# A change to a kernel

A Trainium2 kernel in raw Bass. Each change is traced through the code before it is run; then its result is given, and at the end why.

## The inputs

From the reference program:

~~~python
D_MODEL = 1024
BATCH = 1
SEQ = 2048
DEPTH = 1
DEC_BATCH = 8
DEC_SEQ = 8
PAST_LEN = 2048
PAGE_SIZE = 128
D_MIX = D_MODEL
D_A = D_MIX // 2
HEAD_DIM_A = 64
N_HEADS_A = D_A // HEAD_DIM_A
DILATED_CONFIGS = ((128, 1), (512, 4), (2048, 16))
WINDOW_MAX = 2048
ATTN_BLOCK = 128
ATTN_SCALE = HEAD_DIM_A ** -0.5
NUM_BUCKETS = 32
REL_MAX_DIST = 2048
D_B = D_MIX - D_A
N_HEADS_B = 4
HEAD_V_B = D_B // N_HEADS_B
EXPAND_B = 128
D_F = N_HEADS_B * EXPAND_B
GLA_CHUNK = 64
IN_WIDTHS = (D_A, D_A, D_A, D_A, D_F, D_F, D_B, D_B)
D_IN = sum(IN_WIDTHS)
IN_SPLITS = [int(s) for s in np.cumsum(IN_WIDTHS)[:-1]]
ALPHA = (2.0 * DEPTH) ** 0.25
BETA = (8.0 * DEPTH) ** -0.25
NORM_EPS = 1e-5
kernel_name = "hymba_dilated_hgrn2_deepnorm_step"
_drawn_inputs = setup_inputs
def setup_inputs(seed: int = 0) -> dict:
    key = jax.random.key(seed)
    ks = jax.random.split(key, 12)
    win_buf = min(WINDOW_MAX, PAST_LEN)
    x_prompt = jax.random.normal(ks[0], (BATCH, SEQ, D_MODEL), jnp.float32)
    x_sample = jax.random.normal(ks[1], (DEC_BATCH, DEC_SEQ, D_MODEL), jnp.float32)
    cache_k = jax.random.normal(ks[2], (DEPTH, DEC_BATCH, win_buf, N_HEADS_A, HEAD_DIM_A), jnp.float32)
    cache_v = jax.random.normal(ks[3], (DEPTH, DEC_BATCH, win_buf, N_HEADS_A, HEAD_DIM_A), jnp.float32) * BETA
    state_hgrn = jax.random.normal(ks[4], (DEPTH, DEC_BATCH, N_HEADS_B, EXPAND_B, HEAD_V_B), jnp.float32) * 0.5
    col_scale = jnp.ones((D_IN,), jnp.float32)
    col_scale = col_scale.at[2 * D_A:3 * D_A].set(BETA)
    col_scale = col_scale.at[4 * D_A + 2 * D_F:4 * D_A + 2 * D_F + D_B].set(BETA)
    w_in = jax.random.normal(ks[5], (DEPTH, D_MODEL, D_IN), jnp.float32) * (D_MODEL ** -0.5) * col_scale
    w_out = jax.random.normal(ks[6], (DEPTH, D_MIX, D_MODEL), jnp.float32) * (D_MIX ** -0.5) * BETA
    rel_bias = jax.random.normal(ks[7], (NUM_BUCKETS, N_HEADS_A), jnp.float32) * 0.5
    lb_param = jax.random.normal(ks[8], (DEPTH + 1, D_F), jnp.float32) * 0.5
    hgrn_norm_g = 1.0 + 0.05 * jax.random.normal(ks[9], (DEPTH, HEAD_V_B), jnp.float32)
    ln_g = 1.0 + 0.05 * jax.random.normal(ks[10], (DEPTH, D_MODEL), jnp.float32)
    ln_b = 0.02 * jax.random.normal(ks[11], (DEPTH, D_MODEL), jnp.float32)
    return {"x_prompt": x_prompt, "x_sample": x_sample, "cache_k": cache_k, "cache_v": cache_v,
            "state_hgrn": state_hgrn, "w_in": w_in, "w_out": w_out, "rel_bias": rel_bias,
            "lb_param": lb_param, "hgrn_norm_g": hgrn_norm_g, "ln_g": ln_g, "ln_b": ln_b}
def setup_inputs(seed=0):
    import zlib
    import numpy as np
    out = dict(_drawn_inputs(seed))
    spreads = {}
    factors = {'rel_bias': 8.0, 'hgrn_norm_g': 4.879, 'ln_b': 2.835}
    for name, (base, spread) in spreads.items():
        noise = np.random.default_rng([zlib.crc32(name.encode()), seed]).standard_normal(out[name].shape)
        drawn = base * np.exp(spread * noise) if base else spread * noise
        out[name] = __import__('jax').numpy.asarray(drawn.astype(out[name].dtype))
    for name, factor in factors.items():
        out[name] = (out[name] * factor).astype(out[name].dtype)
    return out
~~~

## The kernel

This version passes the check below. Parts that the changes do not touch are left out, as marked.

~~~python
from contextlib import ExitStack
import numpy as np
import concourse.bass as bass
from concourse import mybir
F32 = mybir.dt.float32
F32R = mybir.dt.float32r
I32 = mybir.dt.int32
ALU = mybir.AluOpType
ACT = mybir.ActivationFunctionType
AX = mybir.AxisListType.X
P = 128
D = 1024
KD = D // P
T = 2048
NB, NT = 8, 8
TS = NB * NT
TT = T + TS
HA, DA = 8, 64
WA = HA * DA
NG = HA // 2
HB, DB = 4, 128
WB = HB * DB
WIN = 2048
DILS = (1, 4, 16)
NC = len(DILS)
BAND = 128
WROWS = WIN // (2 * NT)
BUCKETS, MAX_DIST = 32, 2048
SCALE = DA ** -0.5
ALPHA = 2.0 ** 0.25
# ... lines 31 to 35 left out
CH = 128
SEG = 512
NSEG = T // SEG
NCK = SEG // CH
PLEVELS = (1, 2, 4, 8, 16, 32, 64)
LEVELS = (4, 2, 1)
LB = 3 * BAND
# ... lines 43 to 82 left out
    def sb(name, shape, dt=F32):
        return ctx.enter_context(nc.sbuf_tensor(name, shape, dt))
# ... lines 85 to 90 left out
    b, (keys, old_keys, values, old_values) = n // 2, win
# ... lines 92 to 103 left out
        sb, ps, sem = region(ctx, nc)
# ... lines 105 to 190 left out
        sb, ps, sem = region(ctx, nc)
# ... lines 192 to 317 left out
def bias_vectors(ctx, nc, bank, rel_bias, expand, rep_p, rep_d):
    N = NC * LB + LD
    parts = [(x, min(512, N - x)) for x in range(0, N, 512)]
    sb, _, sem = region(ctx, nc)
# ... lines 322 to 350 left out
def hgrn_prompt(nc, projT, projN, lbT, level_masks, diag_mask, ident_d, o_b, state_out):
    NG2 = HB // 2
    ND = 2 * NG2
    NL = len(PLEVELS)
    NA = ND + NL * NG2
    NU = NL * NG2
    with ExitStack() as ctx:
        sb, ps, sem = region(ctx, nc)
# ... lines 359 to 362 left out
        ident = sb("ident3", [P, P])
# ... lines 364 to 368 left out
        S = sb("S", [P, 2, HB, DB])
        ost = sb("ost", [P, 2, NCK, WB])
        a_ps = ps("a_ps", [P, 3, 512])
        t_ps, o_ps, s_ps = ps("t_ps", [P, 512]), ps("o_ps", [P, 2, 512]), ps("s_ps", [P, 2, 512])
        qk_landed, v_landed, ost_free = ([sem(f"h_{n}{u}") for u in range(2)] for n in ("qk_landed", "v_landed", "ost_free"))
        const, state_kept = sem("h_const"), sem("state_kept")
        lbs, bounds, zeroed, lb_step = sem("h_lbs"), sem("h_bounds"), sem("h_zeroed"), sem("h_lb_step")
        fk_done, q1_done, a_done, upd_done, mask_done = (sem(f"h_{n}") for n in ("fk_done", "q1_done", "a_done", "upd_done", "mask_done"))
        k_upd = sem("h_k_upd")
        t_done, khn_done, ds_done, s_done, o_done, o_out = (
            sem(f"h_{n}") for n in ("t_done", "khn_done", "ds_done", "s_done", "o_done", "o_out"))
        TURN, DELTA, OUT = (0, 1, 2, 3), (4, 6, 8, 10), (5, 7, 9, 11)
        with nc.Block() as block:
            @block.sync
            def _(sp):
                for dst, src in ((lbp[:], lbT), (lmask[:], level_masks), (dmask[:], diag_mask), (ident[:], ident_d)):
                    sp.dma_start(dst, src).then_inc(const, 16)
                def load(s):
# ... lines 387 to 389 left out
                    sp.dma_start(sg[:, u], projT[12:16, :, t0:t0 + SEG].rearrange("h p t -> p h t")).then_inc(qk_landed[u], 16)
# ... lines 391 to 393 left out
                    sp.dma_start(q[:, u], projT[8:12, :, t0:t0 + SEG].rearrange("h p t -> p h t")).then_inc(qk_landed[u], 16)
                    if s >= 2:
                        sp.wait_ge(o_done, NCK * (s - 1))
                    sp.dma_start(v[:, u], projN[t0:t0 + SEG, 2 * WB:3 * WB].rearrange("(c p) v -> p c v", p=P)
                                 ).then_inc(v_landed[u], 16)
                def store(s):
                    u, t0 = s % 2, s * SEG
                    sp.wait_ge(o_out, NCK * (s + 1))
                    sp.dma_start(o_b[t0:t0 + SEG, :].rearrange("(c p) v -> p c v", p=P), ost[:, u]).then_inc(ost_free[u], 16)
# ... lines 403 to 416 left out
            def _(act):
                def decays(s):
# ... lines 419 to 423 left out
                    for h in range(HB):
                        nc.scalar.activation(kd[:, u, h], sg[:, u, h], ACT.Identity, bias=oml[:, h:h + 1], scale=noml[:, h:h + 1])
                        ins = nc.scalar.activation(fd[:, u, h], sg[:, u, h], ACT.Identity, bias=lb[:, h:h + 1], scale=oml[:, h:h + 1])
                    ins.then_inc(fk_done, 1)
                def outputs(s):
                    u = s % 2
                    for c in range(NCK):
# ... lines 431 to 433 left out
                        nc.scalar.activation(khn[:, u, c], t_ps[:], ACT.Copy).then_inc(khn_done, 1)
                    if s >= 2:
                        act.wait_ge(ost_free[u], 16 * (s // 2))
                    for c in range(NCK):
                        act.wait_ge(o_done, NCK * s + c + 1)
                        nc.scalar.activation(ost[:, u, c], o_ps[:, c % 2], ACT.Copy).then_inc(o_out, 1)
# ... lines 440 to 449 left out
            def _(pool):
                nc.gpsimd.memset(at[:], 0.0).then_inc(zeroed, 1)
            @block.vector
            def _(dve):
# ... lines 454 to 464 left out
                tt(lb[:], lbp[:, 0], lbm[:], ALU.mult).then_inc(lb_step, 1)
                dve.wait_ge(lb_step, 4)
                nc.vector.tensor_scalar(oml[:], lb[:], -1.0, 1.0, ALU.mult, ALU.add).then_inc(lb_step, 1)
                dve.wait_ge(lb_step, 5)
                nc.vector.tensor_scalar(noml[:], oml[:], -1.0, None, ALU.mult).then_inc(bounds, 1)
                nc.vector.memset(S[:, 0], 0.0).then_inc(s_done, 1)
                dve.wait_ge(zeroed, 1)
                def pair(tile, u, g, h):
                    return tile[:, u, 2 * g:2 * g + 2].rearrange("p h t -> p (h t)").rearrange("p (n two j) -> p n two j", two=2, j=h)
                def first_products(s):
# ... lines 475 to 477 left out
                    if s >= 2:
                        dve.wait_ge(o_done, NCK * (s - 1))
                    for g in range(NG2):
                        c = slice(2 * g, 2 * g + 2)
                        tt(qd[:, u, c], q[:, u, c], fd[:, u, c], ALU.mult).then_inc(q1_done, 1)
                def widen(s, n, g):
# ... lines 484 to 488 left out
                    tt(kv[:, :, 0], kv[:, :, 0], fv[:, :, 1, h - 1:h].to_broadcast([P, nb, h]), ALU.mult).then_inc(k_upd, 1)
                    dve.wait_ge(k_upd, NU * s + NG2 * n + g + 1)
                    tt(fv[:, :, 1, h - 1], fv[:, :, 1, h - 1], fv[:, :, 0, h - 1], ALU.mult).then_inc(upd_done, 1)
                def keep(s, j):
# ... lines 493 to 504 left out
                    src = a_ps[:, i % 3].rearrange("p (a n j) -> p a n j", n=nb, j=h)
                    m = lmask[:, n].rearrange("p (n j) -> p n j", j=h).unsqueeze(1).to_broadcast([P, NCK * 2, nb, h])
                    nc.vector.copy_predicated(dst, m, src).then_inc(mask_done, 1)
                def advance(s, c):
# ... lines 509 to 511 left out
                    if i >= 1:
                        dve.wait_ge(o_done, i)
                    for h in range(HB):
                        ins = nc.vector.scalar_tensor_tensor(
                            S[:, (i + 1) % 2, h], S[:, i % 2, h], fd[:, u, h, (c + 1) * CH - 1:(c + 1) * CH],
                            s_ps[:, i % 2, h * DB:(h + 1) * DB], ALU.mult, ALU.add)
                    ins.then_inc(s_done, 1)
                for s in range(NSEG):
                    first_products(s)
                    for j in range(NA):
# ... lines 522 to 524 left out
                        if s >= 2 and j == 0:
                            dve.wait_ge(o_done, NCK * (s - 1))
# ... lines 527 to 532 left out
            def _(pe):
                def score(s, j):
# ... lines 535 to 537 left out
                    if j < ND:
                        g, x = divmod(j, 2)
                        for a in range(4):
                            c, h = 2 * x + a // 2, 2 * g + a % 2
                            t0 = c * CH
                            mm = pe.matmul(a_ps[:, i % 3, a * CH:(a + 1) * CH], kd[:, u, h, t0:t0 + CH], q[:, u, h, t0:t0 + CH],
                                           start=True, stop=True)
                        mm.then_inc(a_done, 1)
# ... lines 546 to 548 left out
                    for a in range(2 * NCK):
                        c, h = a // 2, 2 * g + a % 2
                        t0, w = c * CH, PLEVELS[n]
                        late = qd[:, u, h, t0:t0 + CH].rearrange("p (n two j) -> p n two j", two=2, j=w)[:, :, 1, :]
                        mm = pe.matmul(a_ps[:, i % 3, a * CH // 2:(a + 1) * CH // 2].rearrange("p (n j) -> p n j", j=w),
                                       kd[:, u, h, t0:t0 + CH], late, start=True, stop=True)
                    mm.then_inc(a_done, 1)
                def turn_keys(s, c):
# ... lines 557 to 560 left out
                    for h in range(HB):
                        mm = pe.transpose(t_ps[:, h * P:(h + 1) * P], kd[:, u, h, c * CH:(c + 1) * CH], ident[:])
                    mm.then_inc(t_done, 1)
                def delta(s, c):
# ... lines 565 to 569 left out
                    for h in range(HB):
                        cols = slice(h * DB, (h + 1) * DB)
                        mm = pe.matmul(s_ps[:, i % 2, cols], khn[:, u, c, cols], v[:, u, c, cols], start=True, stop=True)
                    mm.then_inc(ds_done, 1)
                def read_out(s, c):
# ... lines 575 to 579 left out
                    for h in range(HB):
                        cols = slice(h * DB, (h + 1) * DB)
                        pe.matmul(o_ps[:, i % 2, cols], qd[:, u, h, c * CH:(c + 1) * CH], S[:, i % 2, h], start=True, stop=False)
                        mm = pe.matmul(o_ps[:, i % 2, cols], at[:, u, h // 2, 2 * c + h % 2], v[:, u, c, cols], start=False, stop=True)
                    mm.then_inc(o_done, 1)
# ... lines 585 to 602 left out
def hgrn_sample(ctx, nc, bank, bank_read, projT, projN, lbT, scan_mask, level_masks, row_mask, ident_d, state_in, o_b, state_out):
    N = HB * TS
    levels = [h for h in LEVELS if h < NT]
    NL = len(levels)
    flat = lambda ap: ap.rearrange("p h t -> p (h t)")
    sb, _, sem = region(ctx, nc)
    lbp, lbs_ = sb("s_lbp", [P, 2, HB]), sb("s_lbs", [P, 4, HB])
    reset, masks = sb("s_reset", [P, N]), sb("s_masks", [TS, NL + 1, TS], I32)
    rowm, ident = sb("s_rowm", [TS, NB]), sb("s_ident", [P, P])
# ... lines 612 to 618 left out
    t_ps, o_ps, s_ps = bank[0:TS, 1], bank[0:TS, 2], bank[:, 3:5]
    landed, stored, chain, act_done, a_done, took = (sem(f"s_{n}") for n in ("landed", "stored", "chain", "act_done", "a_done", "took"))
    t_done, khm_done, ds_done, s_done, o_done, mems = (sem(f"s_{n}") for n in ("t_done", "khm_done", "ds_done", "s_done", "o_done", "mems"))
    lvl = sem("s_lvl")
    def sync(sp):
        for dst, src in ((lbp[:], lbT), (reset[:], scan_mask), (masks[:], level_masks), (rowm[:], row_mask),
# ... lines 625 to 628 left out
            sp.dma_start(dst, src).then_inc(landed, 16)
# ... lines 630 to 638 left out
    def scalar(act):
# ... lines 640 to 642 left out
        for h in range(HB):
            ins = nc.scalar.activation(g[:, h], sg[:, h], ACT.Ln, bias=lbs_[:, 1, h:h + 1], scale=lbs_[:, 2, h:h + 1])
        ins.then_inc(act_done, 1)
# ... lines 646 to 655 left out
    def vector(dve):
        steps = [0]
        def then(ins, more=None):
            steps[0] += 1
            ins.then_inc(chain, 1)
# ... lines 661 to 679 left out
        for n in range(NL + 1):
            w, mid = (2 * levels[n], levels[n] - 1) if n < NL else (NT, NT - 1)
# ... lines 682 to 685 left out
            if n == NL:
                break
            then(tt(kl[:], k[:], ed[:], ALU.mult))
            then(tt(ql[:], q[:], ed[:], ALU.mult), took)
            dve.wait_ge(a_done, n + 1)
            then(nc.vector.copy_predicated(at[:], masks[:, n].unsqueeze(1).to_broadcast([TS, HB, TS]), a_ps))
        then(tt(kh[:], k[:], ed[:], ALU.mult), took)
        dve.wait_ge(a_done, NL + 1)
        then(nc.vector.copy_predicated(at[:], masks[:, NL].unsqueeze(1).to_broadcast([TS, HB, TS]), a_ps))
        then(tt(qe[:], q[:], eb[:], ALU.mult))
        for s in range(NB):
            c = slice(s * NT, (s + 1) * NT)
            ins = nc.vector.tensor_copy(qem[:, s, :, c], qe[:, :, c])
        ins.then_inc(khm_done, 1)
        dve.wait_ge(t_done, 1)
        then(nc.vector.tensor_copy(khn[:], t_ps))
        for s in range(NB):
            ins = nc.vector.tensor_scalar(khm[:, s], khn[:], rowm[:, s:s + 1], None, ALU.mult)
        ins.then_inc(khm_done, 1)
        dve.wait_ge(o_done, 1)
        then(nc.vector.tensor_copy(ost[:], o_ps), took)
        for s in range(NB):
            dve.wait_ge(ds_done, s + 1)
            for h in range(HB):
                e = s * NT + NT - 1
                ins = nc.vector.scalar_tensor_tensor(S0[:, s, h], S0[:, s, h], eb[:, h, e:e + 1],
                                                     s_ps[:, s % 2, h * DB:(h + 1) * DB], ALU.mult, ALU.add)
            ins.then_inc(s_done, 1)
    def tensor(pe):
        pe.wait_ge(*bank_read)
        for n in range(NL + 1):
            pe.wait_ge(took, n + 1)
            lhs, rhs = (kl, ql) if n < NL else (k, q)
            for h in range(HB):
                mm = pe.matmul(a_ps[:, h], lhs[:, h], rhs[:, h], start=True, stop=True)
            mm.then_inc(a_done, 1)
        for h in range(HB):
            mm = pe.transpose(t_ps[:, h * P:(h + 1) * P], kh[:, h], ident[:])
        mm.then_inc(t_done, 1)
        pe.wait_ge(khm_done, 1)
        for h in range(HB):
            o = o_ps[:, h * DB:(h + 1) * DB]
            for s in range(NB):
                pe.matmul(o, qem[:, s, h], S0[:, s, h], start=(s == 0), stop=False)
            mm = pe.matmul(o, at[:, h], v[:, h * DB:(h + 1) * DB], start=False, stop=True)
        mm.then_inc(o_done, 1)
        pe.wait_ge(khm_done, 2)
        for s in range(NB):
            if s >= 2:
                pe.wait_ge(s_done, s - 1)
            for h in range(HB):
                mm = pe.matmul(s_ps[:, s % 2, h * DB:(h + 1) * DB], khm[:, s, h * DB:(h + 1) * DB],
                               v[:, h * DB:(h + 1) * DB], start=True, stop=True)
            mm.then_inc(ds_done, 1)
    return dict(load=sync, store=store, gpsimd=gpsimd, scalar=scalar, vector=vector, tensor=tensor, read=(s_done, NB))
def attention_prompt(nc, projT, projN, rep_p, ident_d, partials):
# ... lines 742 to 764 left out
    with ExitStack() as ctx:
        sb, ps, sem = region(ctx, nc)
        ident = sb("a_ident", [P, P])
# ... lines 768 to 770 left out
        bias = sb("a_bias", [P, 2, 2, NC, 2 * P])
        prob = sb("a_prob", [P, 4, 2, 2 * P])
        probT = sb("a_probT", [P, 3, 4, P])
        stage = sb("a_stage", [P, 2, NBK, 2, OW])
        s_ps, t_ps, o_ps = ps("a_s_ps", [P, 3, 512]), ps("a_t_ps", [P, 3, 512]), ps("a_o_ps", [P, 2, 512])
# ... lines 776 to 781 left out
        bias_landed = [sem(f"a_bias_landed{u}") for u in range(2)]
        NLD = 6
        with nc.Block() as block:
            @block.sync
            def _(sp):
                sp.dma_start(ident[:], ident_d).then_inc(const, 16)
                sp.sem_inc(stage_free[0], 16)
                sp.sem_inc(stage_free[1], 16)
                def load_bias(g):
                    u = g % 2
                    L = HA * NC * LB
                    for x in range(2):
                        src = bass.AP(tensor=rep_p.tensor, offset=(2 * g + x) * NC * LB + P - 1,
                                      ap=[[L - 1, P], [LB, NC], [1, 2 * P]])
                        sp.dma_start(bias[:, u, x], src).then_inc(bias_landed[u], 16)
# ... lines 797 to 813 left out
                for g in range(NG):
                    for c, d in enumerate(DILS):
# ... lines 816 to 818 left out
                        src = stage[:, w].rearrange("p (r j) h w -> p r j (h w)", r=d)
                        if c == 1:
                            for j in range(NBK // d):
                                sp.dma_start(rows[:, :, j], src[:, :, j]).then_inc(stage_free[w], 16)
                        else:
                            a, b = (rows[:, 0], src[:, 0]) if d == 1 else (rows[:, :, 0], src[:, :, 0])
# ... lines 825 to 828 left out
                    if g + 2 < NG:
# ... lines 830 to 832 left out
                for w in range(2):
                    sp.wait_ge(stage_free[w], 16 + 64 * NC * NG // 2)
            @block.gpsimd
            def _(pool):
                def load(g, x, w):
                    for half in range(2):
                        pool.dma_start(raw[half * DA:(half + 1) * DA, w], projT[w * NG + g, x * DA:(x + 1) * DA, 0:T]
                                       ).then_inc(raw_landed[w], 16)
                with pool.Fori(0, NG // 2) as i:
                    for u in range(2):
                        g = 2 * i + u
                        load(g, 0, 0)
                        for x in range(2):
                            for w in range(2):
# ... lines 847 to 856 left out
                                if w == 0:
                                    r = slice(DA, P)
# ... lines 859 to 867 left out
            def _(dve):
# ... lines 869 to 871 left out
                with dve.Fori(0, NG // 2) as i:
                    for n in range(2 * NU + 3):
                        if n < 2 * NU:
                            u, c, x, b = unit(n)
                            w = stage_slot(u, c)
                            if n % NU == 0:
                                dve.wait_ge(bias_landed[u], 32 * (i + 1))
# ... lines 879 to 884 left out
                            for y in range(2):
                                m = P * block_keys(c, b + y)[2]
                                ins = nc.vector.tensor_tensor_reduce(
                                    prob[:, n % 4, y, 2 * P - m:], s_ps[:, n % 3, y * 2 * P + 2 * P - m:(y + 1) * 2 * P],
                                    bias[:, u, x, c, 2 * P - m:], -SCALE, 3e38, ALU.add, ALU.min,
                                    stage[:, w, b + y, x, DA + 1:DA + 2])
                            ins.then_inc(p_done, 1)
                        if n >= 3:
# ... lines 893 to 897 left out
                            nc.vector.tensor_copy(probT[:, m % 3].rearrange("p a k -> p (a k)")[:, 0:width],
                                                  t_ps[:, m % 3, 0:width]).then_inc(pt_done, 1)
            @block.scalar
            def _(act):
                with act.Fori(0, NG // 2) as i:
                    for n in range(2 * NU + 5):
                        if n < 2 * NU:
                            u, c, x, b = unit(n)
                            act.wait_ge(p_done, 2 * NU * i + n + 4)
                            for y in range(2):
                                m = P * block_keys(c, b + y)[2]
                                pr = prob[:, n % 4, y, 2 * P - m:]
                                st = stage[:, stage_slot(u, c), b + y, x]
                                ins = nc.scalar.activation(pr, pr, ACT.Exp, bias=st[:, DA + 1:DA + 2], scale=-1.0,
                                                           accum_out=st[:, DA:DA + 1])
                            ins.then_inc(e_done, 1)
                        m = n - 5
                        if m >= 0 and m % 4 == 3:
                            u, c, x, b = unit(m - 3)
                            act.wait_ge(pv_done, 2 * NU * i + m + 4)
                            nc.scalar.activation(stage[:, stage_slot(u, c), b:b + 8, x, 0:DA],
                                                 o_ps[:, (m // 4) % 2].rearrange("p (b d) -> p b d", d=DA),
                                                 ACT.Copy).then_inc(o_out, 1)
            @block.tensor
            def _(pe):
                def warm_up():
                    for _ in range(WARM):
                        pe.matmul(t_ps[:, 0, 0:P], ident[:], ident[:], start=True, stop=True)
# ... lines 926 to 929 left out
                with pe.Fori(0, NG // 2) as i:
# ... lines 931 to 933 left out
                    for n in range(2 * NU + 4):
                        if n < 2 * NU:
# ... lines 936 to 940 left out
                            for y in range(2):
                                q0, k0, m = block_keys(c, b + y)
                                ks = slice(k0, k0 + d * (m * P - 1) + 1, d)
                                for a, k2 in enumerate((khi, klo)):
                                    mm = pe.matmul(s_ps[:, n % 3, y * 2 * P + (2 - m) * P:(y + 1) * 2 * P],
                                                   q2[:, u, x, q0:q0 + d * (P - 1) + 1:d], k2[:, u, x, ks],
                                                   start=(a == 0), stop=(a == 1))
                            mm.then_inc(s_done, 1)
                        if 2 <= n < 2 * NU + 2:
                            m = n - 2
                            _, c, x, b = unit(m)
                            pe.wait_ge(e_done, 2 * NU * i + m + 1)
                            pe.wait_ge(pt_done, 2 * NU * i + m + 1)
                            for a, (y, _, place) in enumerate(tiles(c, b)):
                                mm = pe.transpose(t_ps[:, m % 3, a * P:(a + 1) * P],
                                                  prob[:, m % 4, y, place * P:(place + 1) * P], ident[:])
                            mm.then_inc(t_done, 1)
                        if n >= 4:
                            m = n - 4
                            u, c, x, b = unit(m)
                            if m % NU == 0:
                                pe.wait_ge(landed[u], 16 * NLD * (i + 1))
                            pe.wait_ge(pt_done, 2 * NU * i + m + 4)
                            if m % 4 == 0:
                                pe.wait_ge(o_out, 2 * NGRP * i + m // 4 + 1)
                            ts = tiles(c, b)
                            for a, (y, vt, _) in enumerate(ts):
                                col = (2 * (m % 4) + y) * DA
                                mm = pe.matmul(o_ps[:, (m // 4) % 2, col:col + DA], probT[:, m % 3, a],
                                               v[:, u, c, vt, x * DA:(x + 1) * DA],
                                               start=(a == 0 or ts[a - 1][0] != y),
                                               stop=(a == len(ts) - 1 or ts[a + 1][0] != y))
                            mm.then_inc(pv_done, 1)
def attention_sample(ctx, nc, bank, bank_read, repeated, projT, projN, cache_kT, cache_v, rep_d, ident_d, attn_s):
    FAR = WIN - 512
# ... lines 976 to 982 stand in the diff
    NKT = len(ktiles)
    NVL = 2 + NH // P
    sb, _, sem = region(ctx, nc)
    ident = sb("d_ident", [P, P])
    klow, khigh = sb("d_klow", [P, 2, NG, NL]), sb("d_khigh", [P, 2, NG, NH])
# ... lines 988 to 1000 stand in the diff
    e_done, r_done, t_done, pt_done, pv_done, o_done, turn_pe = (
        sem(f"d_{n}") for n in ("e_done", "r_done", "t_done", "pt_done", "pv_done", "o_done", "turn_pe"))
    def turns(eng, turn):
        with eng.Fori(0, NB // 2 - 1) as i:
            for u in range(2):
                turn(2 * i + u, i, u, 2)
        for u in range(2):
            turn(NB - 2 + u, NB // 2 - 1, u, 1 - u)
    def load_keys(sp, s):
        u, src = s % 2, cache_kT[s].rearrange("(g p) a m r -> p g a (m r)", p=P)
        sp.dma_start(klow[:, u], src[:, :, 0]).then_inc(k_landed[u], 16)
        sp.dma_start(khigh[:, u], src[:, :, 1, NL - NH:NL]).then_inc(k_landed[u], 16)
    def load_values(sp, s):
        u, src = s % 2, cache_v[s].rearrange("(m a r) d -> m a r d", a=2, r=NT)
        sp.dma_start(vlow[:, u], src[:, 0]).then_inc(v_landed[u], 16)
        for a in range(NH // P):
            m0 = FAR // (2 * NT) + a * P // NT
            sp.dma_start(vhigh[:, u, a], src[m0:m0 + P // NT, 1]).then_inc(v_landed[u], 16)
        sp.dma_start(vn[:, u], projN[T + s * NT:T + (s + 1) * NT, 0:WA]).then_inc(v_landed[u], 16)
    def load(sp):
        sp.dma_start(ident[:], ident_d).then_inc(const, 16)
        sp.dma_start(qs[:], projT[0:NG, :, T:TT].rearrange("g p t -> p g t")).then_inc(const, 16)
        sp.dma_start(ks[:], projT[NG:2 * NG, :, T:TT].rearrange("g p t -> p g t")).then_inc(const, 16)
        for s in range(2):
            load_keys(sp, s)
        for s in range(2):
            load_values(sp, s)
    def sync(sp):
        for s in range(NB):
            if s + 2 < NB:
                sp.wait_ge(qk_done, s + 1)
                load_keys(sp, s + 2)
                sp.wait_ge(pv_done, s + 3)
# ... lines 1034 to 1053 stand in the diff
            dve.wait_ge(qk_done, s + 1)
            dve.sem_inc(turn, 1)
            by = bias[:, 0:WIN].rearrange("p (m a r) -> p m a r", a=2, r=NT)
            cut = lambda ap: ap.rearrange("p (m r) -> p m r", r=NT)
            half, m0 = NL // 2, FAR // (2 * NT)
            parts = ((cut(prob[:, u, 0:half]), cut(s_ps[:, 0]), by[:, 0:WROWS // 2, 0]),
                     (cut(prob[:, u, half:NL]), cut(s_ps[:, 1]), by[:, WROWS // 2:, 0]),
                     (cut(prob[:, u, NL:NL + NH]), cut(s_ps[:, 2, 0:NH]), by[:, m0:, 1]),
                     (prob[:, u, NL + NH:], s_ps[:, 2, NH:NH + NT], bias[:, WIN:]))
            for n, (o, sc, bb) in enumerate(parts):
                ins = nc.vector.tensor_tensor_reduce(o, sc, bb, -SCALE, 3e38, ALU.add, ALU.min, mn[:, n:n + 1])
            ins.then_inc(min_done, 1)
            dve.wait_ge(min_done, s + 1)
            nc.vector.tensor_reduce(nm[:, u:u + 1], mn[:], AX, ALU.min).then_inc(nm_done, 1)
# ... lines 1068 to 1074 stand in the diff
        dve.wait_ge(bias_landed, 16 * HA)
        scores(0, 0)
        def turn_of(s, i, u, ahead):
            if ahead >= 1:
                scores(s + 1, 1 - u)
            if ahead >= 2:
                queries(s + 2, u)
            dve.wait_ge(e_done, s + 1)
            nc.vector.reciprocal(den[:, u:u + 1], den[:, u:u + 1]).then_inc(r_done, 1)
            dve.wait_ge(r_done, s + 1)
            dve.wait_ge(out_free[u], 16 * HA * (i + 1))
            dve.wait_ge(pv_done, s + 3)
            dve.sem_inc(turn, 1)
            nc.vector.tensor_scalar(out[:, u], o_ps[:, u], den[:, u:u + 1], None, ALU.mult).then_inc(o_done, 1)
# ... lines 1089 to 1097 stand in the diff
                                 accum_out=den[:, u:u + 1]).then_inc(e_done, 1)
# ... lines 1099 to 1108 stand in the diff
        exponentials(0, 0)
        turns(act, turn_of)
    def tensor(pe):
# ... lines 1112 to 1122 stand in the diff
        pe.sem_inc(pv_done, 2)
        pe.wait_ge(const, 16 * 3)
        pe.wait_ge(*bank_read)
        scores(0, 0, 0)
        def turn_of(s, i, u, ahead):
            pe.wait_ge(e_done, s + 1)
# ... lines 1129 to 1136 stand in the diff
                scores(s + 1, i + u, 1 - u)
            pe.wait_ge(pt_done, s + 2)
            pe.wait_ge(o_done, s + 1)
# ... lines 1140 to 1152 stand in the diff
        attn = attention_sample(ctx, nc, bank, hgrn["read"], bias["repeated"], projT, projN, a["cache_kT"], a["cache_v"],
                                rep_d, a["ident"], attn_s)
        with nc.Block() as block:
            @block.sync
            def _(sp):
                bias["load"](sp)
                hgrn["load"](sp)
                bias["repeat"](sp)
                attn["load"](sp)
                hgrn["store"](sp)
                attn["sync"](sp)
            @block.gpsimd
            def _(pool):
                hgrn["gpsimd"](pool)
                attn["gpsimd"](pool)
            @block.scalar
            def _(act):
                hgrn["scalar"](act)
                attn["scalar"](act)
            @block.vector
            def _(dve):
                bias["vector"](dve)
                hgrn["vector"](dve)
                attn["vector"](dve)
            @block.tensor
            def _(pe):
                bias["tensor"](pe)
                hgrn["tensor"](pe)
                attn["tensor"](pe)
def merge_and_project(nc, x_all, partials, attn_s, projN, o_b, w_o, norm_g, ln_g, ln_b, ident_d, y, copied):
    NTL = T // P
    H = 512
    NALL = NTL + 1
    rows_in = [P] * NTL + [TS]
    with ExitStack() as ctx:
        sb, ps, sem = region(ctx, nc)
        ident = sb("m_ident", [P, P])
# ... lines 1190 to 1194 left out
        pt = sb("m_part", [P, 2, NC, HA, OW])
        gate, ob = sb("m_gate", [P, 2, 2, H]), sb("m_ob", [P, 2, H])
        mn, wexp, wd, dsum = sb("m_mn", [P, HA]), sb("m_wexp", [P, NC, HA]), sb("m_wd", [P, NC, HA]), sb("m_dsum", [P, HA])
# ... lines 1198 to 1204 left out
        t_ps, z_ps = ps("m_t_ps", [P, 2, 2, H]), ps("m_z_ps", [P, 2, 2, H])
# ... lines 1206 to 1215 left out
        with nc.Block() as block:
            @block.sync
            def _(sp):
                def load(t):
# ... lines 1220 to 1225 left out
                    sp.dma_start(gate[0:n, u, 1], projN[rows, 3 * WA:4 * WA]).then_inc(landed[u], 16)
                    sp.dma_start(gate[0:n, u, 0], projN[rows, WA:2 * WA]).then_inc(landed[u], 16)
# ... lines 1228 to 1235 left out
                sp.dma_start(ident[:], ident_d).then_inc(const, 16)
# ... lines 1237 to 1240 left out
                for dst, src in ((lgb[:], ln_g), (lbb[:], ln_b)):
                    sp.dma_start(dst, src[0:1, :].to_broadcast([P, D])).then_inc(const, 16)
# ... lines 1243 to 1259 left out
            def _(act):
                def squares(t):
# ... lines 1262 to 1265 left out
                    for h in range(HB):
                        ins = nc.scalar.activation(sq[0:n, u, h], ob[0:n, u, h * DB:(h + 1) * DB], ACT.Square,
                                                   scale=DB ** -0.5, accum_out=ms[0:n, u, h:h + 1])
                    ins.then_inc(sq_done, 1)
# ... lines 1270 to 1272 left out
                def split_weights(k):
                    act.wait_ge(w_landed[k], 16)
                    nc.scalar.activation(whi[:, k], wraw[:, k], ACT.Copy).then_inc(w_hi, 1)
                def round_mix(t):
# ... lines 1277 to 1282 left out
                    tp = t_ps[:, u].rearrange("p g (k n) -> p g k n", k=4)
                    nc.scalar.activation(mhi[:, u, 0:4, 0:n], tp[:, 0, :, 0:n], ACT.Copy)
                    nc.scalar.activation(mhi[:, u, 4:8, 0:n], tp[:, 1, :, 0:n], ACT.Copy,
# ... lines 1286 to 1324 left out
            def _(dve):
                tt, stt = nc.vector.tensor_tensor, nc.vector.scalar_tensor_tensor
                AS = 8
                def combine(t):
# ... lines 1329 to 1332 left out
                    if not sample:
                        nmx = pt[r, u, :, :, DA + 1]
                        tt(mn[r], nmx[:, 0], nmx[:, 1], ALU.min).then_inc(mn_done, 1)
                        dve.wait_ge(mn_done, 2 * t + 1)
                        tt(mn[r], mn[r], nmx[:, 2], ALU.min).then_inc(mn_done, 1)
                        dve.wait_ge(mn_done, 2 * t + 2)
                        tt(wd[r], mn[r].unsqueeze(1).to_broadcast([n, NC, HA]), nmx, ALU.subtract).then_inc(d_done, 1)
# ... lines 1340 to 1342 left out
                    for h in range(HB):
                        c = slice(h * DB, (h + 1) * DB)
                        last = stt(mix[r, u, H + h * DB:H + (h + 1) * DB], ob[r, u, c], rs[r, u, h:h + 1], gate[r, u, 1, c],
                                   ALU.mult, ALU.mult)
                    a = mix[r, u, 0:H]
                    if sample:
                        tt(a, mixa[r], gate[r, u, 0], ALU.mult).then_inc(mix_done, 1)
                        return
                    dve.wait_ge(wexp_done, t + 1)
                    tt(wd[r], wexp[r], pt[r, u, :, :, DA], ALU.mult).then_inc(a_step, 1)
# ... lines 1353 to 1359 left out
                    tt(wexp[r], wexp[r], dsum[r].unsqueeze(1).to_broadcast([n, NC, HA]), ALU.mult).then_inc(a_step, 1)
                    dve.wait_ge(a_step, AS * t + 5)
                    po = pt[r, u].rearrange("p c h w -> p (c h) w")[:, :, 0:DA]
                    wv = wexp[r].rearrange("p c h -> p (c h)").unsqueeze(2).to_broadcast([n, NC * HA, DA])
                    tt(po, po, wv, ALU.mult).then_inc(a_step, 1)
                    dve.wait_ge(a_step, AS * t + 6)
                    av = a.rearrange("p (h d) -> p h d", h=HA)
                    tt(av, pt[r, u, 0, :, 0:DA], pt[r, u, 1, :, 0:DA], ALU.add).then_inc(a_step, 1)
                    dve.wait_ge(a_step, AS * t + 7)
                    tt(av, av, pt[r, u, 2, :, 0:DA], ALU.add).then_inc(a_step, 1)
                    dve.wait_ge(a_step, AS * t + 8)
                    tt(a, a, gate[r, u, 0], ALU.mult).then_inc(mix_done, 1)
                def residual(t):
# ... lines 1373 to 1376 left out
                    for g in range(2):
                        c = slice(g * H, (g + 1) * H)
                        ins = stt(z[r, c], xt[r, t % 4, c], ALPHA, z_ps[r, w, g], ALU.mult, ALU.add)
                    ins.then_inc(zr, 1)
                    dve.wait_ge(zr, t + 1)
                    for g in range(2):
                        ins = nc.vector.bn_stats(st[r, g], z[r, g * H:(g + 1) * H])
                    ins.then_inc(bn_done, 1)
# ... lines 1385 to 1390 left out
                def normalise(t):
# ... lines 1392 to 1397 left out
                    stt(yt[r, w], z[r], mv[r, 0:1], lgb[r], ALU.subtract, ALU.mult).then_inc(yc_done, 1)
                    dve.wait_ge(yc_done, t + 1)
                    dve.wait_ge(rstd_done, t + 1)
                    stt(yt[r, w], yt[r, w], rstd[r], lbb[r], ALU.mult, ALU.add).then_inc(y_done, 1)
                def rest_of_mix(t):
# ... lines 1403 to 1406 left out
                    tp = t_ps[:, u].rearrange("p g (k n) -> p g k n", k=4)
                    tt(mlo[:, u, 0:4, 0:n], tp[:, 0, :, 0:n], mhi[:, u, 0:4, 0:n].bitcast(F32), ALU.subtract)
                    stt(mlo[:, u, 4:8, 0:n], tp[:, 1, :, 0:n], ngt[:, 0:1], mhi[:, u, 4:8, 0:n].bitcast(F32),
                        ALU.mult, ALU.subtract).then_inc(mlo_done, 1)
# ... lines 1411 to 1426 left out
            def _(pe):
                def transposes(t):
# ... lines 1429 to 1432 left out
                    for k in range(KD):
                        mm = pe.transpose(t_ps[:, u, k // 4, (k % 4) * P:(k % 4) * P + n], mix[0:n, u, k * P:(k + 1) * P],
                                          ident[0:n, 0:n])
                    mm.then_inc(t_done, 1)
                def project(t):
# ... lines 1438 to 1441 left out
                    for k in range(KD):
                        if t == 0:
                            pe.wait_ge(w_lo, k + 1)
                        for a, (m, ww) in enumerate(((mhi, whi), (mhi, wlo), (mlo, whi))):
                            for g in range(2):
                                mm = pe.matmul(z_ps[0:n, w, g], m[:, w, k, 0:n], ww[:, k, g * H:(g + 1) * H],
                                               start=(k == 0 and a == 0), stop=(k == KD - 1 and a == 2))
                    mm.then_inc(z_done, 1)
# ... lines 1450 to 1455 left out
def build(nc, a, o):
# ... lines 1457 to 1460 left out
    with nc.semaphore("win_copied") as copied:
# ... lines 1462 to 1471 left out
def kernel(x_prompt, x_sample, cache_k, cache_v, state_hgrn, w_in, w_out, rel_bias, lb_param, hgrn_norm_g,
# ... lines 1473 to 1499 left out
    ins = {k[3:]: nc.dram_tensor(k, v.shape, mybir.dt.from_np(v.dtype), kind="ExternalInput").ap()
# ... lines 1501 to 1510 left out
~~~

## The check

Each version is built for the chip and then run in the instruction-level simulator with its race detector on. The run must end, and the outputs must be finite and agree with the reference within bounds. A version can fail by a data race, a semaphore race, a deadlock, NaN or inf, wrong values, a read of memory that it has not written, or a refusal by the build. The simulator fills memory that was never written with NaN and refuses most reads of bytes that still belong to an earlier tile.

## Change 1, to the kernel above

~~~diff
--- before.py
+++ after.py
@@ -976,7 +976,7 @@
     NL = WROWS * NT
     NH = (WIN - FAR) // 2
     NK = NL + NH + NT
-    R = HA * NT
+    Q = 32
     ktiles = ([slice(a, NL, NT) for a in range(NT)] + [slice(NL + a * P, NL + (a + 1) * P) for a in range(NH // P)]
               + [slice(NL + NH, NK)])
     rows_of = [P] * (NT + NH // P) + [NT]
@@ -988,13 +988,13 @@
     vlow, vhigh = sb("d_vlow", [P, 2, NT, WA]), sb("d_vhigh", [P, 2, NH // P, WA])
     vn = sb("d_vn", [NT, 2, WA])
     qs, ks = sb("d_qs", [P, NG, TS]), sb("d_ks", [P, NG, TS])
-    qb = sb("d_qb", [P, NG, 2, R])
+    qb = sb("d_qb", [P, NG, 2, Q])
     kn = sb("d_kn", [P, 2, NG, NT])
-    bias = sb("d_bias", [R, WIN + NT])
-    prob, probT = sb("d_prob", [R, 2, NK]), sb("d_probT", [P, 2, NKT, R])
-    mn, nm, den = sb("d_mn", [R, 4]), sb("d_nm", [R, 2]), sb("d_den", [R, 2])
-    out = sb("d_out", [R, 2, WA])
-    s_ps, t_ps, o_ps = bank[0:R, 0:3], bank[:, 3:5], bank[0:R, 5:7]
+    bias = sb("d_bias", [P, WIN + NT])
+    prob, probT = sb("d_prob", [P, 2, NK]), sb("d_probT", [P, 2, NKT, P])
+    mn, nm, den = sb("d_mn", [P, 4]), sb("d_nm", [P, 2]), sb("d_den", [P, 2])
+    out = sb("d_out", [P, 2, P])
+    s_ps, t_ps, o_ps = bank[:, 0:3], bank[:, 3:6], bank[:, 6:8, 0:P]
     k_landed, v_landed, out_free = ([sem(f"d_{n}{u}") for u in range(2)] for n in ("k_landed", "v_landed", "out_free"))
     const, bias_landed, zeroed, q_done, qk_done, turn, min_done, nm_done = (
         sem(f"d_{n}") for n in ("const", "bias_landed", "zeroed", "q_done", "qk_done", "turn", "min_done", "nm_done"))
@@ -1034,20 +1034,20 @@
                 load_values(sp, s + 2)
             sp.wait_ge(o_done, s + 3)
             for h in range(HA):
+                r, c = Q * (h // 2) + NT * (h % 2), DA * (h % 2)
                 sp.dma_start(attn_s[s * NT:(s + 1) * NT, h * DA:(h + 1) * DA],
-                             out[h * NT:(h + 1) * NT, s % 2, h * DA:(h + 1) * DA]).then_inc(out_free[s % 2], 16)
+                             out[r:r + NT, s % 2, c:c + DA]).then_inc(out_free[s % 2], 16)
         for u in range(2):
             sp.wait_ge(out_free[u], 16 * HA * (NB // 2 + 1))
     def gpsimd(pool):
         nc.gpsimd.memset(qb[:], 0.0).then_inc(zeroed, 1)
+        nc.gpsimd.memset(bias[:], 0.0).then_inc(zeroed, 1)
     def vector(dve):
         def queries(s, u):
             c = bass.ds(s * NT, NT)
             for x in range(2):
                 r = slice(x * DA, (x + 1) * DA)
-                for g in range(NG):
-                    col = (2 * g + x) * NT
-                    nc.vector.tensor_copy(qb[r, g, u, col:col + NT], qs[r, g, c])
+                nc.vector.tensor_copy(qb[r, :, u, x * NT:(x + 1) * NT], qs[r, :, c])
             nc.vector.tensor_copy(kn[:, u], ks[:, :, c]).then_inc(q_done, 1)
         def scores(s, u):
             dve.wait_ge(t_done, s + 1)
@@ -1068,7 +1068,7 @@
         for u in range(2):
             dve.sem_inc(out_free[u], 16 * HA)
         dve.sem_inc(o_done, 2)
-        dve.wait_ge(zeroed, 1)
+        dve.wait_ge(zeroed, 2)
         dve.wait_ge(const, 16 * 3)
         queries(0, 0)
         queries(1, 1)
@@ -1089,9 +1089,11 @@
         turns(dve, turn_of)
     def scalar(act):
         act.wait_ge(repeated, 32)
+        act.wait_ge(zeroed, 2)
         for h in range(HA):
+            r = Q * (h // 2) + NT * (h % 2)
             src = bass.AP(tensor=rep_d.tensor, offset=h * LD + NT - 1, ap=[[HA * LD - 1, NT], [1, WIN + NT]])
-            act.dma_start(bias[h * NT:(h + 1) * NT, :], src).then_inc(bias_landed, 16)
+            act.dma_start(bias[r:r + NT, :], src).then_inc(bias_landed, 16)
         def exponentials(s, u):
             act.wait_ge(nm_done, s + 1)
             nc.scalar.activation(prob[:, u], prob[:, u], ACT.Exp, bias=nm[:, u:u + 1], scale=-1.0,
@@ -1099,10 +1101,10 @@
         def turn_of(s, i, u, ahead):
             act.wait_ge(t_done, s + 3)
             act.wait_ge(pv_done, s + 1)
-            for t0, t1 in ((0, 8), (8, NKT - 1), (NKT - 1, NKT)):
-                w, c = rows_of[t0], (t0 % 8) * R
-                ins = nc.scalar.activation(probT[0:w, u, t0:t1].rearrange("p a k -> p (a k)"),
-                                           t_ps[0:w, t0 // 8, c:c + (t1 - t0) * R], ACT.Copy)
+            for t0, t1 in ((0, 4), (4, 8), (8, NKT - 1), (NKT - 1, NKT)):
+                w, c = rows_of[t0], (t0 % 4) * P
+                ins = nc.scalar.activation(probT[0:w, u, t0:t1].rearrange("p a r -> p (a r)"),
+                                           t_ps[0:w, t0 // 4, c:c + (t1 - t0) * P], ACT.Copy)
             ins.then_inc(pt_done, 1)
             if ahead >= 1:
                 exponentials(s + 1, 1 - u)
@@ -1112,11 +1114,11 @@
         def scores(s, i, u):
             pe.wait_ge(q_done, s + 1)
             pe.wait_ge(k_landed[u], 32 * (i + 1))
-            parts = [(s_ps[:, 0], lambda g: klow[:, u, g, 0:512]), (s_ps[:, 1], lambda g: klow[:, u, g, 512:NL]),
-                     (s_ps[:, 2, 0:NH], lambda g: khigh[:, u, g]), (s_ps[:, 2, NH:NH + NT], lambda g: kn[:, u, g])]
-            for o, keys in parts:
+            parts = [(0, 0, 512, lambda g: klow[:, u, g, 0:512]), (1, 0, 512, lambda g: klow[:, u, g, 512:NL]),
+                     (2, 0, NH, lambda g: khigh[:, u, g]), (2, NH, NT, lambda g: kn[:, u, g])]
+            for n, c, w, keys in parts:
                 for g in range(NG):
-                    mm = pe.matmul(o, qb[:, g, u], keys(g), start=(g == 0), stop=(g == NG - 1))
+                    mm = pe.matmul(s_ps[g * Q:(g + 1) * Q, n, c:c + w], qb[:, g, u], keys(g), start=True, stop=True)
             mm.then_inc(qk_done, 1)
         pe.sem_inc(t_done, 2)
         pe.sem_inc(pt_done, 1)
@@ -1129,8 +1131,7 @@
             pe.wait_ge(pt_done, s + 1)
             pe.sem_inc(turn_pe, 1)
             for a, cols in enumerate(ktiles):
-                mm = pe.transpose(t_ps[0:rows_of[a], a // 8, (a % 8) * R:(a % 8 + 1) * R], prob[:, u, cols],
-                                  ident[0:R, 0:R])
+                mm = pe.transpose(t_ps[0:rows_of[a], a // 4, (a % 4) * P:(a % 4 + 1) * P], prob[:, u, cols], ident[:])
             mm.then_inc(t_done, 1)
             if ahead >= 1:
                 pe.wait_ge(nm_done, s + 1)
@@ -1140,13 +1141,15 @@
             pe.wait_ge(v_landed[u], 16 * NVL * (i + 1))
             values = ([vlow[:, u, a] for a in range(NT)] + [vhigh[:, u, a] for a in range(NH // P)] + [vn[:, u]])
             for a, vv in enumerate(values):
-                mm = pe.matmul(o_ps[:, u], probT[0:rows_of[a], u, a], vv, start=(a == 0), stop=(a == NKT - 1))
+                for g in range(NG):
+                    mm = pe.matmul(o_ps[g * Q:(g + 1) * Q, u], probT[0:rows_of[a], u, a, g * Q:(g + 1) * Q],
+                                   vv[:, g * P:(g + 1) * P], start=(a == 0), stop=(a == NKT - 1))
             mm.then_inc(pv_done, 1)
         turns(pe, turn_of)
     return dict(load=load, sync=sync, gpsimd=gpsimd, scalar=scalar, vector=vector, tensor=tensor)
 def sample_branches(nc, projT, projN, a, rep_p, rep_d, o_b, attn_s, state_out):
     with ExitStack() as ctx:
-        bank = ctx.enter_context(nc.psum_tensor("sample_banks", [P, 7, 512], F32))
+        bank = ctx.enter_context(nc.psum_tensor("sample_banks", [P, 8, 512], F32))
         bias = bias_vectors(ctx, nc, bank, a["rel_bias"], a["expand"], rep_p, rep_d)
         hgrn = hgrn_sample(ctx, nc, bank, bias["read"], projT, projN, a["lbT"], a["go_on_s"], a["smask"], a["rowm"],
                            a["ident"], a["state"], o_b, state_out)
~~~

### Trace

1. The hunks in order.
 - `R = HA * NT` (64) becomes `Q = 32`.
 - The buffers `qb`, `bias`, `prob`, `probT`, `mn`, `nm`, `den` and `out` change shape. `s_ps` covers banks 0-2 on all partitions, `t_ps` banks 3-5, `o_ps` banks 6-7 columns 0:128.
 - The output store reads row `32*(h//2)+8*(h%2)`, column `64*(h%2)`.
 - Pool adds a memset of `bias`, and `zeroed` now reaches 2.
 - `queries` uses one copy per half x.
 - DVE waits `zeroed` at 2, and Activation adds the same wait before its DMAs into new rows of `bias`.
 - The ACT copies out of `t_ps` go from three to four, with four tiles per bank.
 - Score matmuls write one quadrant per g; transposes are 128 wide; value matmuls write one quadrant per g.
 - The tensor `sample_banks` grows from 7 to 8 banks.

2. Constants. NL = 128*8 = 1024, FAR = 1536, NH = 256, NK = 1288. `ktiles` has 8+2+1 = 11 entries, so NKT = 11 and `rows_of` is 128 ten times, then 8. Three banks of four 128-column tiles hold 12, so 11 fit.

3. Is any use of `R` left? The printed lines and the new sides of the hunks name only `Q`, `P` and `r`. No lines of this function are left out. No stale name remains.

4. PSUM space. Eight banks of 2 KiB fill the 16 KiB partition. Could another tensor be live? `hgrn_prompt` takes 3+1+2+2 = 8 banks and `attention_prompt` 3+3+2 = 8, each within its own `ExitStack`, so nothing persistent holds a bank. Inside `sample_branches`, hgrn and attention slice `bank`, and `bias_vectors` receives it and drops the region's PSUM allocator with `_`. It fits.

5. SBUF growth per partition: `qb` 2048 to 1024 bytes, `probT` 5632 to 11264, `out` 4096 to 1024. `bias`, `prob`, `mn`, `nm` and `den` cost the same, because fewer partitions reserve the same bytes. The net is +1536 bytes. Declarations of hgrn and bias buffers are left out, so the total cannot be formed; this stays a small residual risk.

6. Queries. `qb[r, :, u, x*NT:(x+1)*NT]` receives `qs[r, :, c]`: both are 64 partitions by 4 by 8. For x=0, partitions 0-63 fill columns 0-7; for x=1, partitions 64-127 fill columns 8-15. Input and output start in the same quadrant. Columns 16-31 and the cross halves stay zero from the Pool memset, which `dve.wait_ge(zeroed, 2)` orders first. The increment remains on the final `kn` copy, on the same FIFO engine. Refilling slot u happens after `scores(s + 1, 1 - u)` has waited `qk_done` at s+2, so the PE reads of slot u for turn s are past.

7. Scores. For g=0..3, `s_ps[g*Q:(g+1)*Q, n, c:c+w]` is 32 by w; stationary `qb[:, g, u]` is 128 by 32; moving is 128 by 512, 512, 256 or 8. Each product contracts the two heads of group g, and zero columns give zero rows. Column c of the stationary operand is row 32g+c, so head 2g+x lands at 32g+8x. Start partitions are 0, 32, 64, 96, which the Trainium skill's TensorE page lists as legal column tiles. Every matmul is a closed group (`start=True, stop=True`). In bank 2 the second part starts at column 256; its start clears bits, not the first part's data, and nothing accumulates there later. That is harmless.

8. Does DVE read anything unwritten in `s_ps`? It reads all 128 partitions of banks 0 and 1 and columns 0:264 of bank 2. All four quadrants of those columns are written before `qk_done`, whose increment sits on the last matmul, and matmuls complete in program order.

9. Bias rows. Pool zeroes all 128 rows. The DMA for h=0 writes rows 0-7, h=1 rows 8-15, h=2 rows 32-39, h=7 rows 104-111. `act.wait_ge(zeroed, 2)` needs both memsets, as only two increments exist, so memset and DMA are ordered. DVE waits `bias_landed` at 128, eight DMAs of 16, plus `zeroed` at 2. Can the new wait deadlock? Pool's attention part waits for nothing printed; hgrn's gpsimd part lies before it and its lines are left out, but DVE already waited on this same semaphore's first step behind it. No cycle appears.

10. Padding rows downstream: score 0 and bias 0 make the minimum 0, exp gives 1, and `den` is 1288. The reciprocal is finite. No NaN enters the transposes.

11. Transposes. Input `prob[:, u, cols]` is 128 by w and `ident[:]` 128 by 128. Tile 0 goes to bank 3 columns 0:128; tile 7 to bank 4 columns 384:512; tile 10 to bank 5, rows 0:8, columns 256:384. The ACT trips are: (0,4) bank index 0, c=0, 512 columns; (4,8) index 1, c=0; (8,10) index 2, c=0, 256 columns; (10,11) index 2, c=256, w=8. Each matches what was written, and the `probT` slices have equal sizes.
 The copy waits `t_done` at s+3 (2 + s+1), turn s's transposes wait `pt_done` at s+1 (1 + s), so PE and ACT take turns on banks 3-5.

12. Value matmuls, the riskiest change. Loop a outer, g inner, so four groups are open at once in bank 6+u. At a=0 each g carries start. Would g=1's start erase g=0's bits? The Trainium skill's PSUM page says the zero region is the bank by the quadrants written, and that groups in different quadrants of one bank are independent. Each output is exactly one quadrant, `o_ps[g*Q:(g+1)*Q, u]`, so a=1 adds properly. At a=10 the operands are 8 partitions starting at 0 for both `probT[0:8, ...]` and `vn`. That is a smaller row extent than a=9's into the same bank; matmuls start and complete in order, and the wide one covers the full rows, so no separate row tile runs beside it by design. The simulator's view of this is not stated by a page.
 Shapes: stationary 128 by 32, moving `vv[:, g*P:(g+1)*P]` 128 by 128, output 32 by 128. Row 32g+8x takes head 2g+x's weights, and its columns 64x:64x+64 are that head's values.

13. Slots of `o_ps`: banks 6 and 7. PE waits `o_done` at s+1, seeded with 2, so at s=2 it needs one real read, that of s=0. DVE waits `pv_done` at s+3, also seeded 2, so turn s is complete. At s=7, the needs are 8 and 10, both reachable.

14. Earlier users of the banks. Attention PE waits `bank_read` = (`s_done`, 8) of hgrn. hgrn's DVE reads of `t_ps` and `o_ps` precede that on the same queue, and hgrn's PE waited for bias's read. Banks 5-7 thus have no open earlier reader.

15. Store. `out[r:r + NT, s % 2, c:c + DA]` for h=3: r=40, c=64; row 40 is group 1, x=1, head 3. The tensor_scalar writes all of `out[:, u]`, 128 by 128, from `o_ps[:, u]` of the same size. Eight DMAs of 16 per slot keep `out_free` counts at 16*HA.

16. Weighing. Index mapping, bits, waits and coverage all agree. The riskiest access is the four interleaved accumulation groups in one bank, closed by the quadrant slice `o_ps[g*Q:(g+1)*Q, u]`. Residual risks are a builder objection to output at partition 96 and the unseen SBUF total. The forecast is a pass.

Verdict before the run: it passes the check (chance of passing: 81 in 100).

### Result

The version passed the check. It also gave the right result on a Trainium2 chip.

## Why change 1 passed

A near version failed with a data race:

~~~text
PsumBankConflict: PSUM bank conflict (core 0): PE WRITE(sample_banks) and the earlier DVE READ(sample_banks) both use PSUM bank 6, partitions 0-31, and nothing orders them: the earlier instruction is DVE instruction #229 and engine PE is only synchronized with DVE instructions through #227.
[cut]
~~~

From that version to this one:

~~~diff
--- before.py
+++ after.py
@@ -995,5 +995,5 @@
     mn, nm, den = sb("d_mn", [P, 4]), sb("d_nm", [P, 2]), sb("d_den", [P, 2])
     out = sb("d_out", [P, 2, P])
-    s_ps, t_ps, o_ps = bank[:, 0:3], bank[:, 3:6], bank[:, 6]
+    s_ps, t_ps, o_ps = bank[:, 0:3], bank[:, 3:6], bank[:, 6:8, 0:P]
     k_landed, v_landed, out_free = ([sem(f"d_{n}{u}") for u in range(2)] for n in ("k_landed", "v_landed", "out_free"))
     const, bias_landed, zeroed, q_done, qk_done, turn, min_done, nm_done = (
@@ -1086,5 +1086,5 @@
             dve.wait_ge(pv_done, s + 3)
             dve.sem_inc(turn, 1)
-            nc.vector.tensor_scalar(out[:, u], o_ps[:, u * P:(u + 1) * P], den[:, u:u + 1], None, ALU.mult).then_inc(o_done, 1)
+            nc.vector.tensor_scalar(out[:, u], o_ps[:, u], den[:, u:u + 1], None, ALU.mult).then_inc(o_done, 1)
         turns(dve, turn_of)
     def scalar(act):
@@ -1143,5 +1143,5 @@
             for a, vv in enumerate(values):
                 for g in range(NG):
-                    mm = pe.matmul(o_ps[g * Q:(g + 1) * Q, u * P:(u + 1) * P], probT[0:rows_of[a], u, a, g * Q:(g + 1) * Q],
+                    mm = pe.matmul(o_ps[g * Q:(g + 1) * Q, u], probT[0:rows_of[a], u, a, g * Q:(g + 1) * Q],
                                    vv[:, g * P:(g + 1) * P], start=(a == 0), stop=(a == NKT - 1))
             mm.then_inc(pv_done, 1)
@@ -1150,5 +1150,5 @@
 def sample_branches(nc, projT, projN, a, rep_p, rep_d, o_b, attn_s, state_out):
     with ExitStack() as ctx:
-        bank = ctx.enter_context(nc.psum_tensor("sample_banks", [P, 7, 512], F32))
+        bank = ctx.enter_context(nc.psum_tensor("sample_banks", [P, 8, 512], F32))
         bias = bias_vectors(ctx, nc, bank, a["rel_bias"], a["expand"], rep_p, rep_d)
         hgrn = hgrn_sample(ctx, nc, bank, bias["read"], projT, projN, a["lbT"], a["go_on_s"], a["smask"], a["rowm"],
~~~

The place most easily broken is `o_ps` between neighbouring turns. In turn s, PE waits `pe.wait_ge(o_done, s + 1)`. DVE seeds that count with `dve.sem_inc(o_done, 2)`, so the wait proves only that turn s-2's read is done. Turn s may therefore write while DVE still reads turn s-1's output.

That is safe only if the two turns use different banks. `o_ps = ... bank[:, 6:8, 0:P]` with `o_ps[:, u]` puts even turns in bank 6 and odd turns in bank 7; `"sample_banks", [P, 8, 512]` supplies bank 7.

The near version kept the same wait but split one bank by columns, `bank[:, 6]` with `u * P:(u + 1) * P`. Its message names a PE write and an earlier DVE read in bank 6, partitions 0-31, with nothing ordering them. Likely these are a value matmul of g=0 and the previous turn's `tensor_scalar`; the message prints no lines. The skill's PSUM page gives the rule: disjoint columns of one bank and quadrant still collide, reads against writes included.

Within one turn, the four open groups stay apart because each writes its own quadrant.

The trace in hindsight. The forecast was right. Step 13 decided it: banks 6 and 7, and at s=2 the wait needs one real read, that of s=0, which used the same bank. It did not spell out that turn s-1's read stays unordered, so that separate banks are essential.

Recounted: 11 tiles, +1536 bytes, bank 5 columns 256:384 for tile 10, row 40 for h=3, waits 8 and 10 at s=7.

Step 5's SBUF total, step 9's Pool lines of hgrn and step 14's bias reads rest on left-out lines. The pass settles build space, output at partition 96 and the 8-row last tile in the simulator; the chip run gave the right result too.

To carry over. When a PSUM output alternates between two slots and the writer waits only for the read two turns back, check that the slots lie in different banks (or quadrants), not merely in different columns of one bank.
